# A change to a kernel

A Trainium2 kernel in raw Bass. Each change is traced through the code before it is run; then its result is given, and at the end why.

## The inputs

From the reference program:

~~~python
D_MODEL = 2048
BATCH = 1
SEQ = 256
DEPTH = 1
N_MEM = 256
MEM_HEADS = 4
MEM_HD = 256
BRANCH_WIDTH = 1024
MEM_WIDTH = MEM_HEADS * MEM_HD
HG_HEADS = 8
HG_DK = 128
HG_DV = 128
HG_WIDTH = HG_HEADS * HG_DK
HG_CHUNK = 64
MLA_HEADS = 8
MLA_Q_RANK = 512
MLA_KV_RANK = 512
MLA_NOPE = 128
MLA_ROPE = 64
MLA_V = 128
MLA_QK = MLA_NOPE + MLA_ROPE
MLA_WIDTH = MLA_HEADS * MLA_V
ROPE_THETA = 10000.0
Q_BLOCK = 128
N_BRANCH = 3
D_FF = -(-8 * D_MODEL // (3 * 256)) * 256
ALPHA = (2.0 * DEPTH) ** 0.25
BETA = (8.0 * DEPTH) ** -0.25
LN_EPS = 1e-5
RMS_EPS = 1e-6
IN_SPLITS = (HG_WIDTH, HG_WIDTH, HG_WIDTH, HG_WIDTH, HG_WIDTH,
             MLA_Q_RANK, MLA_KV_RANK, MLA_ROPE, MEM_WIDTH, N_BRANCH * D_MODEL)
IN_WIDTH = sum(IN_SPLITS)
kernel_name = "hybrid_hgrn2_mla_memory_deepnorm_encoder"
_drawn_inputs = setup_inputs
def setup_inputs(seed: int = 0) -> dict:
    key = jax.random.key(seed)
    ks = jax.random.split(key, 24)
    f32 = jnp.float32
    L = DEPTH
    def nrm(k, shape, scale):
        return jax.random.normal(k, shape, f32) * scale
    def gain(k, shape):
        return 1.0 + 0.02 * jax.random.normal(k, shape, f32)
    return {
        "x": nrm(ks[0], (BATCH, SEQ, D_MODEL), 1.0),
        "mem": nrm(ks[1], (BATCH, N_MEM, D_MODEL), 1.0),
        "positions": jnp.tile(jnp.arange(SEQ, dtype=jnp.int32)[None, :], (BATCH, 1)),
        "ln_emb_g": gain(ks[2], (D_MODEL,)),
        "ln_emb_b": nrm(ks[3], (D_MODEL,), 0.02),
        "hgrn_lb_logits": nrm(ks[4], (2, DEPTH + 1, HG_WIDTH), 0.5),
        "w_in": nrm(ks[5], (L, D_MODEL, IN_WIDTH), D_MODEL ** -0.5),
        "hgrn_norm_g": gain(ks[6], (L, HG_DV)),
        "mla_g_cq": gain(ks[7], (L, MLA_Q_RANK)),
        "mla_g_ckv": gain(ks[8], (L, MLA_KV_RANK)),
        "mla_w_uq": nrm(ks[9], (L, MLA_Q_RANK, MLA_HEADS * MLA_QK), MLA_Q_RANK ** -0.5),
        "mla_w_ukv": nrm(ks[10], (L, MLA_KV_RANK, MLA_HEADS * (MLA_NOPE + MLA_V)), MLA_KV_RANK ** -0.5),
        "mem_w_kv": nrm(ks[11], (L, D_MODEL, 2 * MEM_WIDTH), D_MODEL ** -0.5),
        "w_branch": nrm(ks[12], (L, N_BRANCH, BRANCH_WIDTH, D_MODEL), BETA * BRANCH_WIDTH ** -0.5),
        "w_o": nrm(ks[13], (L, D_MODEL, D_MODEL), BETA * D_MODEL ** -0.5),
        "ln1_g": gain(ks[14], (L, D_MODEL)),
        "ln1_b": nrm(ks[15], (L, D_MODEL), 0.02),
        "w_ffn_gate": nrm(ks[16], (L, D_MODEL, D_FF), D_MODEL ** -0.5),
        "w_ffn_up": nrm(ks[17], (L, D_MODEL, D_FF), D_MODEL ** -0.5),
        "w_ffn_down": nrm(ks[18], (L, D_FF, D_MODEL), BETA * D_FF ** -0.5),
        "ln2_g": gain(ks[19], (L, D_MODEL)),
        "ln2_b": nrm(ks[20], (L, D_MODEL), 0.02),
    }
def setup_inputs(seed=0):
    import zlib
    import numpy as np
    out = dict(_drawn_inputs(seed))
    spreads = {}
    factors = {'mem': 3.369,
     'ln_emb_b': 2.709,
     'hgrn_lb_logits': 8.0,
     'hgrn_norm_g': 177.424,
     'mla_g_cq': 8.0,
     'mla_g_ckv': 8.0,
     'mla_w_uq': 3.732,
     'mla_w_ukv': 3.011,
     'mem_w_kv': 3.171,
     'ln1_g': 2.673,
     'ln2_g': 24.731,
     'ln2_b': 24.382,
     'ln1_b': 6.073}
    for name, (base, spread) in spreads.items():
        noise = np.random.default_rng([zlib.crc32(name.encode()), seed]).standard_normal(out[name].shape)
        drawn = base * np.exp(spread * noise) if base else spread * noise
        out[name] = __import__('jax').numpy.asarray(drawn.astype(out[name].dtype))
    for name, factor in factors.items():
        out[name] = (out[name] * factor).astype(out[name].dtype)
    return out
~~~

## The kernel

This version passes the check below. Parts that the changes do not touch are left out, as marked.

~~~python
from contextlib import ExitStack
import numpy as np
import concourse.bass as bass
from concourse import mybir
F32 = mybir.dt.float32
F32R = mybir.dt.float32r
I32 = mybir.dt.int32
ALU = mybir.AluOpType
ACT = mybir.ActivationFunctionType
P = 128
D = 2048
T = 256
TT = T // P
KD = D // P
BW = 1024
NB = BW // P
RANK = 512
KR = RANK // P
HEADS = 8
NOPE, ROPE, VD = 128, 64, 128
# ... lines 21 to 25 left out
ALPHA = 2.0 ** 0.25
LN_EPS, RMS_EPS = 1e-5, 1e-6
MLA_SCALE = float(NOPE + ROPE) ** -0.5
MEM_SCALE = float(MEM_HD) ** -0.5
# ... lines 30 to 33 left out
ROUND = 12582912.0
PHASES = [("mem_k", 8), ("mem_v", 8), ("c_q", 4), ("c_kv", 4), ("f_fw", 8), ("f_bw", 8), ("q_hg", 8), ("i_hg", 8),
          ("uq_nope", 2), ("uq_rope", 1), ("uk", 2), ("uv", 2), ("k_rope", 1), ("q_mem", 8), ("g_hg", 8),
          ("gates", 48), ("branch", 24), ("w_o", 16), ("ffn", 88), ("down", 44)]
FIRST = {}
PIECES = 0
# ... lines 40 to 46 stand in the diff
_g = 0
# ... lines 48 to 54 stand in the diff
STATS_SLOT, NORM_SLOT = 6, 8
CONST_SLOT = 16
LN_SLOT = 11
HG_SLOT, HG_STEPS, PAIRS = FIRST["i_hg"] + 1, 13, 4
HG_END = HG_SLOT + HG_STEPS * PAIRS + 3
ATTN_SLOTS = [FIRST["q_mem"] + 4 + 4 * u for u in range(HEADS)] + [HG_END + 10 + 3 * u for u in range(MEM_HEADS)]
assert ATTN_SLOTS[-1] + 4 < FIRST["branch"]
# ... lines 62 to 67 left out
    def at(self, m):
        assert self.step % m == 0
        return self.c % m
# ... lines 71 to 75 left out
def hg_count(pair, step):
    return 11 * pair + (step if step < 10 else 10)
def encoder_program(nc, stream, mem_t, x, pos, ln_rows, lb_logits, hg_gain, c_gains, inv_freq, identity, level_masks,
# ... lines 79 to 83 left out
    def at(name, kb, shape, dt=F32):
        return nc.alloc_sbuf_tensor_at(name, [P] + shape, dt, offset=base + int(kb * KB))
# ... lines 86 to 88 left out
    act_hi = at("act_hi", 64, [KD, T], F32R)
    act_lo = at("act_lo", 80, [KD, T], F32R)
    ln2_rows = at("ln2_rows", 64, [2, D])
    ident = at("ident", 96, [P])
    masks = at("masks", 96.5, [7, P], I32)
    ones = at("ones", 100, [P])
# ... lines 95 to 97 left out
    small = at("small", 102.5, [256])
    f_fw = at("f_fw", 104, [HEADS, T])
    f_bw = at("f_bw", 112, [HEADS, T])
    q_hg = at("q_hg", 120, [HEADS, T])
    v_hg = at("v_hg", 128, [TT, BW])
# ... lines 103 to 113 left out
    yh_hi = at("yh_hi", 104, [NB, T], F32R)
    yh_lo = at("yh_lo", 112, [NB, T], F32R)
    g_hg = at("g_hg", 128, [HEADS, T])
    q_mem = at("q_mem", 120, [NB, T])
    k_mem = at("k_mem", 128, [NB, T])
    v_mem = at("v_mem", 136, [2, TT, 512])
# ... lines 120 to 126 stand in the diff
    c_lo = at("c_lo", 204, [2 * KR, T], F32R)
    ym_hi = at("ym_hi", 196, [NB, T], F32R)
    ym_lo = at("ym_lo", 204, [NB, T], F32R)
# ... lines 130 to 137 stand in the diff
    mem_raw = at("mem_raw", 164, [KD, T])
    mem_hi = at("mem_hi", 180, [KD, T], F32R)
    mem_lo = at("mem_lo", 196, [KD, T], F32R)
    h_tok = at("h_tok", 104, [TT, D])
    ln0_rows = at("ln0_rows", 120, [2, D])
    gate = at("gate", 176, [3, TT, 512])
    merged = at("merged", 120, [2, TT, 512])
    product = at("product", 128, [TT, 512])
    z = at("z", 196, [TT, D])
# ... lines 147 to 149 left out
    silu = at("silu", 212, [TT, 512])
    ff = at("ff", 216, [TT, 512])
    def cols(a, b):
        return small[:, a:b]
    lbl = small[:, 0:32].rearrange("p (d l h) -> p d l h", d=2, l=2)
    lb = small[:, 32:48].rearrange("p (d h) -> p d h", d=2)
    lb_rest = small[:, 48:64].rearrange("p (d h) -> p d h", d=2)
    lb_max = small[:, 64:80].rearrange("p (d h) -> p d h", d=2)
    hgain = cols(80, 81)
    invf = cols(81, 82)
    cgain = cols(84, 84 + 2 * KR)
    rope_sign = cols(92, 93)
    head_rows = cols(93, 95)
    mv = small[:, 96:100].rearrange("p (t k) -> p t k", t=2)
    rstd = cols(100, 102)
# ... lines 165 to 170 stand in the diff
        side = [ctx.enter_context(nc.psum_tensor(f"side{i}", [P, 512], F32)) for i in range(4)]
        def sem(name):
            return ctx.enter_context(nc.semaphore(name))
        raw_full = [sem(f"raw_full{i}") for i in range(4)]
        h_ready = sem("h_ready")
        l_ready = sem("l_ready")
        piece_used = sem("piece_used")
        pair_free = [sem(f"pair_free{i}") for i in range(2)]
# ... lines 179 to 184 left out
        const_in = sem("const_in")
        ident_in = sem("ident_in")
        ones_set = sem("ones_set")
# ... lines 188 to 193 left out
        turned = sem("turned")
        turned_h = sem("turned_h")
        turned_l = sem("turned_l")
        f_done = sem("f_done")
        lb_diff = sem("lb_diff")
        lb_exp = sem("lb_exp")
# ... lines 200 to 209 stand in the diff
        swapped = sem("swapped")
        rope_turned = sem("rope_turned")
        k_rotated = sem("k_rotated")
        kz_done = sem("kz_done")
        hg_made = sem("hg_made")
        hg_packed_q = sem("hg_packed_q")
# ... lines 216 to 252 left out
        def turn_bank(b, k0):
            if k0 and b >= 6:
                return side[b - 6][:]
            if k0 and b >= 4:
                return pair[(GROUP["w_o"] + 3) % 2][:, b - 4, :]
            return side[b % 4][:]
        def unit_at(n, later):
            return ATTN_SLOTS.index(n - later) if n - later in ATTN_SLOTS else None
        def wait_taken(eng, g):
            g = g if isinstance(g, Nth) else Nth(g)
            eng.wait_ge(pair_free[g.at(2)], g.over(2) + 1)
# ... lines 264 to 267 left out
        def _(sp):
            def phase(name, pattern, **sizes):
                return stream[FIRST[name]:FIRST[name] + dict(PHASES)[name]].rearrange(pattern, **sizes)
            def columns_of_two(n):
                half = 4 * 256
                for name in TWO_BY_256:
                    j = n.c - FIRST[name]
                    if 0 <= j < dict(PHASES)[name]:
# ... lines 276 to 281 stand in the diff
                        else:
                            c, m, q = j // 8, j // 4 % 2, j % 4
                            src = phase(name, "(c h m f) p e -> m f c p h e", h=2, m=2, f=2)[m, q // 2]
                            src = src[c] if n.i is None else src[bass.ds(n.i, 1)].rearrange("o p h e -> p (o h) e")
                        return src[:, :, q % 2 * half:(q % 2 + 1) * half]
            def load(n):
# ... lines 288 to 290 left out
                if part is None:
                    src, dst = stream[n.c] if n.i is None else stream[bass.ds(n.value(), 1)]\
                        .rearrange("o p c -> p (o c)"), raw[:, n.at(4), :]
                else:
                    src, dst = part, raw[:, n.at(4), :].rearrange("p (h c) -> p h c", h=2)
# ... lines 296 to 302 stand in the diff
                    a += 4 * rounds
                for n in range(a, b):
                    load(Nth(n))
            def gain_and_bias(dst, row, r, done):
                sp.dma_start(dst[:, r, :], ln_rows[row + r:row + r + 1, :].to_broadcast([P, D])).then_inc(done, 16)
            for c in range(8):
                two = slice(2 * c, 2 * c + 2)
# ... lines 310 to 315 left out
            for t in range(TT):
# ... lines 317 to 322 left out
            sp.dma_start(ident[:], identity).then_inc(ident_in, 16)
            loads(10, 12)
            sp.dma_start(masks[:], level_masks).then_inc(const_in, 16)
            sp.dma_start(small[:, 0:32], lb_logits).then_inc(const_in, 16)
            sp.dma_start(hgain, hg_gain).then_inc(const_in, 16)
            sp.dma_start(invf, inv_freq).then_inc(const_in, 16)
            sp.dma_start(cgain, c_gains).then_inc(const_in, 16)
            sp.dma_start(cols(92, 95), head_mask).then_inc(const_in, 16)
            sp.dma_start(cos[:].bitcast(I32), pos.to_broadcast([P, T])).then_inc(const_in, 16)
            loads(12, 20)
            sp.wait_ge(h_done, 8)
            for t in range(TT):
# ... lines 335 to 348 left out
            first = FIRST["branch"]
            loads(HG_END + 13, first)
            for k in range(12):
# ... lines 352 to 358 left out
                if k >= 3:
                    wait_taken(sp, GROUP["branch"] + k - 3)
# ... lines 361 to 363 left out
            first = FIRST["w_o"]
# ... lines 365 to 376 left out
            with sp.Fori(0, 11) as i:
                for j in range(8):
                    load(Nth(FIRST["ffn"] + j, i, 8))
# ... lines 380 to 385 left out
            for t in range(TT):
                for c in range(4):
                    part = slice(c * 512, (c + 1) * 512)
                    sp.wait_ge(out_rows, 4 * t + c + 1)
                    sp.dma_start(out[t * P:(t + 1) * P, part], z[:, t, part]).then_inc(out_done, 16)
            sp.wait_ge(out_done, 16 * 4 * TT)
        @block.gpsimd
        def _(pool):
            pool.memset(ones[:], 1.0).then_inc(ones_set, 1)
            def hg_pack_k(p, s):
# ... lines 396 to 401 left out
                if s == 11:
                    pool.wait_ge(hg_taken, hg_count(p, 9) + 1)
                    o = q_hg[:, 2 * p:2 * p + 2, :]
                    pool.tensor_tensor(dst, o, o, ALU.mult).then_inc(hg_packed_k, 1)
# ... lines 406 to 409 left out
                if s == 0:
                    pool.tensor_tensor(dst, pre_c[:], pre_d[:], ALU.add).then_inc(hg_packed_k, 1)
                    return
                w = 1 << (s - 1)
                for hand, src in ((0, pre_c), (1, pre_d)):
                    last = pool.tensor_copy(
# ... lines 416 to 428 stand in the diff
                    hg_pack_k(*now)
        @block.scalar
        def _(act):
            steps = [0]
            def chain(ins):
                steps[0] += 1
                ins.then_inc(act_step, 1)
                act.wait_ge(act_step, steps[0])
            def split_hi(n):
                act.wait_ge(raw_full[n.at(4)], (Nth(n.c // 4, n.i, n.step // 4).value() + 1) * 16)
                act.activation(weight_hi[:, n.at(4), :], raw[:, n.at(4), :], ACT.Copy).then_inc(h_ready, 1)
            def ended(n):
                act.wait_ge(piece_used, n.value() if isinstance(n, Nth) else n)
            def spill_group(n, g, unit, token_major=False):
                ended(n)
                for j in range(2 if token_major else 1):
# ... lines 445 to 447 left out
                    if token_major:
                        src = pair[g % 2][:, j, :]
                        dst = spill[:, w % 4, :]
                    else:
                        src = pair[g % 2][:, :, 0:T]
                        dst = spill[:, w % 4, :].rearrange("p (b t) -> p b t", b=2)
                    ins = act.activation(dst, src, ACT.Copy)
                    if j == (1 if token_major else 0):
                        ins.then_inc(pair_free[g % 2], 1)
                        wait_taken(act, g)
                    else:
                        chain(ins)
                    act.dma_start(scratch[w], spill[:, w % 4, :]).then_inc(spilled[w % 4], 16)
            def take(n, g, dst, func, columns=T):
                ended(n)
                act.activation(dst, pair[g % 2][:, :, 0:columns], func).then_inc(pair_free[g % 2], 1)
            for c in range(8):
                two = slice(2 * c, 2 * c + 2)
                act.wait_ge(mem_in[c], 16)
                act.activation(mem_hi[:, two, :], mem_raw[:, two, :], ACT.Copy).then_inc(mem_h, 1)
# ... lines 468 to 476 left out
            def root(k):
                act.wait_ge(var_ready, k + 1)
                r = rstd[:, k % 2:k % 2 + 1]
                act.activation(r, r, ACT.Sqrt).then_inc(root_ready, 1)
            def turned_part(b, k0):
                act.wait_ge(turned, k0 + b + 1)
                t, k = b // 4, 4 * (b % 4)
                act.activation(act_hi[:, k:k + 4, t * P:(t + 1) * P],
                               turn_bank(b, k0).rearrange("p (k t) -> p k t", k=4), ACT.Copy).then_inc(turned_h, 1)
            def load_table(func):
                act.activation(spare, hgain, func)
            def slot(n):
# ... lines 489 to 491 left out
                if n == CONST_SLOT:
                    act.wait_ge(lb_diff, 1)
                    act.activation(small[:, 0:32], small[:, 0:32], ACT.Exp).then_inc(lb_exp, 1)
# ... lines 495 to 501 left out
                for name, unit, count in (("mem_k", U_KM, 8), ("q_mem", U_QM, 8), ("g_hg", U_G, 8)):
                    j = n - FIRST[name]
                    if 2 <= j <= count and j % 2 == 0:
                        if name == "q_mem" and j == 2:
                            act.wait_ge(kz_done, 1)
                        spill_group(n, GROUP[name] + j // 2 - 1, unit + j // 2 - 1)
                j = n - FIRST["mem_v"]
                if j in (4, 8):
                    spill_group(n, GROUP["mem_v"] + j // 4 - 1, U_VM + 2 * (j // 4 - 1), True)
                j = n - FIRST["gates"]
                if 4 <= j <= 44 and j % 4 == 0:
                    spill_group(n, GROUP["gates"] + j // 4 - 1, U_GATES + 2 * (j // 4 - 1), True)
                for name, dst, func in (("f_fw", f_fw, ACT.Sigmoid), ("f_bw", f_bw, ACT.Sigmoid),
                                        ("q_hg", q_hg, ACT.Silu)):
                    j = n - FIRST[name]
                    if 2 <= j <= 8 and j % 2 == 0:
                        if name == "f_fw" and j == 2:
                            act.wait_ge(h_saved, 32)
                            act.wait_ge(turned, 8)
                        take(n, GROUP[name] + j // 2 - 1, dst[:, j - 2:j, :], func)
                j = n - FIRST["i_hg"]
# ... lines 523 to 539 stand in the diff
                        for b in range(2):
                            two = 2 * (j - 1) + b
                            take(n, GROUP[name] + two, dst[:, 2 * two:2 * two + 2, :], ACT.Copy)
                if n == FIRST["uq_rope"] + 1:
                    for w in range(4):
                        act.wait_ge(spilled[w], 16 * 2)
                    for b in range(2):
                        take(n, GROUP["uq_rope"] + b, rope_x[:, 2 * b:2 * b + 2, :], ACT.Copy)
# ... lines 548 to 550 left out
                if 1 <= j <= 2:
                    take(n, GROUP["uv"] + j - 1, v_mla[:, :, (j - 1) * 512:j * 512], ACT.Copy, 512)
                if n == FIRST["k_rope"] + 1:
                    act.wait_ge(q_rotated, 1)
                    ended(n)
                    g = GROUP["k_rope"]
                    act.activation(rope_x[:, 0, :], pair[g % 2][:, 0, 0:T], ACT.Copy).then_inc(pair_free[g % 2], 1)
# ... lines 558 to 560 left out
                if now and now[1] <= 8:
# ... lines 562 to 566 left out
                    if s == 0:
                        last = act.activation(q_hat[:, k % 2], q_hg[:, 2 * p:2 * p + 2, :], ACT.Copy)
                    else:
                        w = 1 << (s - 1)
                        for hand, src in ((0, pre_b), (1, pre_a)):
                            last = act.activation(
                                q_hat[:, k % 2].rearrange("p h (b e c) -> p (h b) e c", e=2, c=w)[:, :, hand, :],
                                src[:].rearrange("p h (b e c) -> p (h b) e c", e=2, c=w)[:, :, hand, :], ACT.Copy)
                    last.then_inc(hg_packed_q, 1)
                now = hg_at(n, 3)
                if now and now[1] == 11:
                    act.wait_ge(hg_taken, hg_count(*now) + 1)
                    act.activation(hg_rs[:], hg_rs[:], ACT.Sqrt).then_inc(hg_root, 1)
                if n == HG_END + 2:
                    act.wait_ge(g_back, 16)
                    act.activation(g_hg[:], g_hg[:], ACT.Sigmoid).then_inc(g_open, 1)
                if n == HG_END + 4:
                    act.wait_ge(hg_gated, 1)
                    act.activation(yh_hi[:], q_hg[:], ACT.Copy).then_inc(yh_h, 1)
                attention(n)
            def attention(n):
                u = unit_at(n, 1)
                if u is not None:
# ... lines 590 to 592 left out
                    scale = MLA_SCALE if u < HEADS else MEM_SCALE
                    for t in range(TT):
                        last = act.activation(prob[:, t, :], side[2][:, t * T:(t + 1) * T], ACT.Exp,
                                              bias=row_max[:, t:t + 1], scale=scale,
                                              accum_out=row_sum[:, t:t + 1])
                    last.then_inc(exped, 1)
# ... lines 599 to 606 left out
                if u is not None:
                    act.wait_ge(valued, u + 1)
                    if u < HEADS:
                        act.activation(ym_hi[:, u, :], side[3][:, 0:T], ACT.Copy).then_inc(y_h, 1)
# ... lines 611 to 650 left out
            def turned_ff(c):
                for t in range(TT):
                    act.wait_ge(ff_turned, c * 2 + (t + 1))
                    act.activation(ff_hi[:, bass.ds(c * 4, 4), t * P:(t + 1) * P],
                                   side[t][:].rearrange("p (k t) -> p k t", k=4), ACT.Copy).then_inc(ff_h, 1)
            def ffn_columns(i, first):
# ... lines 657 to 660 left out
                for j in range(8):
# ... lines 662 to 664 left out
                    if j == 3:
                        ended(nth(n + 4))
                        wait_taken(act, Nth(g - 1) if first else Nth(g - 1, i, 2))
                        act.activation(silu[:], pair[g % 2][:], ACT.Silu).then_inc(pair_free[g % 2], 1)
# ... lines 669 to 680 left out
        def _(dve):
            steps = [0]
            def chain(ins):
                steps[0] += 1
                ins.then_inc(dve_step, 1)
                dve.wait_ge(dve_step, steps[0])
            def split_lo(n):
                dve.wait_ge(h_ready, (n + 1).value())
                dve.tensor_tensor(weight_lo[:, n.at(4), :], raw[:, n.at(4), :], weight_hi[:, n.at(4), :].bitcast(F32),
                                  ALU.subtract).then_inc(l_ready, 1)
# ... lines 691 to 700 left out
            def row_stats(k, last):
# ... lines 702 to 704 left out
                dve.tensor_scalar(rstd[:, t:t + 1], mv[:, t, 1:2], LN_EPS, None, ALU.add).then_inc(var_ready, 1)
# ... lines 706 to 709 left out
            def norm_part(t, c, src, rows, done):
# ... lines 711 to 714 left out
                dve.scalar_tensor_tensor(out=v, in0=v, scalar=rstd[:, t:t + 1], in1=rows[:, 1, part], op0=ALU.mult,
                                         op1=ALU.add).then_inc(done, 1)
# ... lines 717 to 723 left out
            def lower_bounds(first):
                if first:
                    dve.wait_ge(const_in, 16 * 7)
                    chain(dve.tensor_tensor(lb_max, lbl[:, :, 0, :], lbl[:, :, 1, :], ALU.max))
                    for layer in range(2):
                        ins = dve.tensor_tensor(lbl[:, :, layer, :], lbl[:, :, layer, :], lb_max, ALU.subtract)
                    ins.then_inc(lb_diff, 1)
# ... lines 731 to 736 left out
            def angles():
# ... lines 738 to 747 left out
                dve.tensor_scalar(turns, turns, -1.0, float(np.pi / 2), ALU.mult, ALU.add).then_inc(angle, 1)
            def rotate(dst, blocks, k):
# ... lines 750 to 753 left out
                dve.tensor_tensor(other, other, s, ALU.mult).then_inc(rope_turned, 1)
                dve.wait_ge(rope_turned, k + 1)
                return dve.scalar_tensor_tensor(out=dst, in0=other, scalar=rope_sign, in1=x, op0=ALU.mult, op1=ALU.add)
            def hg_make(p, s):
# ... lines 758 to 764 left out
                if s == 0:
                    if p == 0:
                        for g in (2, 3):
                            wait_taken(dve, GROUP["q_hg"] + g)
# ... lines 769 to 772 left out
                    dve.tensor_tensor(pre_b[:], q_hg[:, hs, :], f_bw[:, hs, :], ALU.mult).then_inc(hg_made, 1)
# ... lines 774 to 779 left out
                def totals(tot, f):
                    if s == 2:
                        return f[:, hs, :].rearrange("p h (b e) -> p (h b) e", e=2)
                    at_ = 2 * T - 4 * T // w
# ... lines 784 to 787 left out
                for a, hand, tot, f in ((pre_a, 1, tot_fw, f_fw), (pre_b, 0, tot_bw, f_bw),
                                        (pre_c, 0, tot_fw, f_fw), (pre_d, 1, tot_bw, f_bw)):
                    by = totals(tot, f)[:, :, 1 - hand:2 - hand].to_broadcast([P, 2 * n, w])
                    last = dve.tensor_tensor(blocks(a, hand), blocks(a, hand), by, ALU.mult)
                if s < 8:
                    at_ = 2 * T - 4 * T // (2 * w)
                    for tot, f in ((tot_fw, f_fw), (tot_bw, f_bw)):
                        pairs = totals(tot, f)
                        flat = tot[:].rearrange("p h t -> p (h t)")
                        last = dve.tensor_tensor(flat[:, at_:at_ + 2 * n], pairs[:, :, 0], pairs[:, :, 1], ALU.mult)
                last.then_inc(hg_made, 1)
            def hg_take(p, s):
# ... lines 800 to 802 left out
                bank = side[k % 2]
# ... lines 804 to 809 left out
                elif s <= 7:
                    mask = masks[:, s - 1:s, :].to_broadcast([P, 4, P])
                    dve.copy_predicated(att[:].rearrange("p h m t -> p (h m) t"), mask,
                                        bank[:].rearrange("p (b t) -> p b t", b=4)).then_inc(hg_taken, 1)
# ... lines 814 to 818 left out
                else:
                    dve.tensor_scalar(hg_rs[:], bank[:].rearrange("p (h t) -> p h t", h=2), 1.0 / P, RMS_EPS, ALU.mult,
                                      ALU.add).then_inc(hg_taken, 1)
# ... lines 822 to 827 left out
            def attention(n):
                u = unit_at(n, 1)
                if u is not None:
# ... lines 831 to 834 left out
                    scale = MLA_SCALE if u < HEADS else MEM_SCALE
                    dve.tensor_scalar(row_max, row_max, -scale, None, ALU.mult).then_inc(maxed, 1)
                u = unit_at(n, 2)
                if u is not None:
                    dve.wait_ge(exped, u + 1)
                    chain(dve.reciprocal(row_sum, row_sum))
                    for t in range(TT):
                        last = dve.tensor_scalar(prob[:, t, :], prob[:, t, :], row_sum[:, t:t + 1], None, ALU.mult)
                    last.then_inc(p_done, 1)
            def attention_lo(n):
                u = unit_at(n, 4)
                if u is not None:
# ... lines 847 to 850 left out
                    else:
                        b = 2 * (u - HEADS)
                        dve.tensor_tensor(yc_lo[:, b:b + 2, :], side[3][:].rearrange("p (k t) -> p k t", k=2),
                                          yc_hi[:, b:b + 2, :].bitcast(F32), ALU.subtract).then_inc(y_l, 1)
            def slot(n):
# ... lines 856 to 866 left out
                if n in (STATS_SLOT, STATS_SLOT + 1):
                    t = n - STATS_SLOT
                    dve.wait_ge(x_in[t], 16)
                    for c in range(4):
                        last = part_stats(t, c, h_tok)
                    row_stats(t, last)
# ... lines 873 to 887 left out
                for d, (name, f) in enumerate((("f_fw", f_fw), ("f_bw", f_bw))):
                    j = n - FIRST[name]
                    if 2 <= j <= 8 and j % 2 == 0:
                        wait_taken(dve, GROUP[name] + j // 2 - 1)
                        for h in (j - 2, j - 1):
                            last = dve.tensor_scalar(f[:, h, :], f[:, h, :], lb_rest[:, d, h:h + 1], lb[:, d, h:h + 1],
# ... lines 894 to 915 stand in the diff
                    dve.wait_ge(trig, 2)
                    rotate(q_rope[:], 4, 0).then_inc(q_rotated, 1)
                if n == FIRST["k_rope"] + 2:
                    wait_taken(dve, GROUP["k_rope"])
                    rotate(rope_x[:, 1:2, :], 1, 1).then_inc(k_rotated, 1)
                    dve.wait_ge(k_rotated, 1)
                    for h in range(2):
                        last = dve.tensor_scalar(k_rope[:, h, :], rope_x[:, 1, :], head_rows[:, h:h + 1], None, ALU.mult)
                    last.then_inc(kz_done, 1)
                if n == HG_END + 3:
                    dve.wait_ge(g_open, 1)
                    dve.wait_ge(hg_normed, 4)
                    dve.tensor_tensor(q_hg[:], q_hg[:], g_hg[:], ALU.mult).then_inc(hg_gated, 1)
                if n == HG_END + 5:
                    dve.wait_ge(yh_h, 1)
                    dve.tensor_tensor(yh_lo[:], q_hg[:], yh_hi[:].bitcast(F32), ALU.subtract).then_inc(yh_l, 1)
                attention_lo(n)
            for n in range(1, FIRST["branch"]):
                slot(n)
            n = FIRST["branch"]
            split_lo(Nth(n + LOOK))
            g0 = GROUP["branch"]
            def lo_of_merged(c):
                for t in range(TT):
                    dve.wait_ge(merged_h, 2 * c + t + 1)
                    hi = act_hi[:, 4 * c:4 * c + 4, t * P:(t + 1) * P]
                    dve.tensor_tensor(act_lo[:, 4 * c:4 * c + 4, t * P:(t + 1) * P],
                                      side[(2 * c + t) % 4][:].rearrange("p (k t) -> p k t", k=4), hi.bitcast(F32),
                                      ALU.subtract).then_inc(merged_l, 1)
            for k in range(12):
# ... lines 946 to 955 left out
                dve.tensor_tensor(dst, pair[group % 2][:], gate[:, k % 3], ALU.mult).then_inc(pair_free[group % 2], 1)
                wait_taken(dve, group)
                if b:
                    dve.tensor_tensor(acc, acc, product[:], ALU.add).then_inc(merge_part if b == 1 else merged_sum, 1)
# ... lines 960 to 962 left out
            def residual(g, c):
                zc = z[:, :, c * 512:(c + 1) * 512]
                dve.scalar_tensor_tensor(out=zc, in0=zc, scalar=ALPHA, in1=pair[g % 2][:], op0=ALU.mult, op1=ALU.add)\
                   .then_inc(pair_free[g % 2], 1)
                wait_taken(dve, g)
                for t in range(TT):
                    last = part_stats(t, c, z)
                return last
            def last_residual(g, k):
                t = k % 2
                zc = z[:, t, 3 * 512:4 * 512]
                ins = dve.scalar_tensor_tensor(out=zc, in0=zc, scalar=ALPHA, in1=pair[g % 2][:, t, :], op0=ALU.mult,
# ... lines 975 to 977 left out
                else:
                    ins.then_inc(pair_free[g % 2], 1)
# ... lines 980 to 1011 left out
            def lo_of_ff(c):
                for t in range(TT):
                    dve.wait_ge(ff_h, c * 2 + (t + 1))
                    dst = bass.ds(c * 4, 4)
                    dve.tensor_tensor(ff_lo[:, dst, t * P:(t + 1) * P],
                                      side[t][:].rearrange("p (k t) -> p k t", k=4),
                                      ff_hi[:, dst, t * P:(t + 1) * P].bitcast(F32), ALU.subtract).then_inc(ff_l, 1)
            def ffn_columns(i, first):
# ... lines 1020 to 1027 left out
                wait_taken(dve, Nth(g) if first else Nth(g, i, 2))
                dve.tensor_tensor(ff[:], pair[(g + 1) % 2][:], silu[:], ALU.mult).then_inc(pair_free[(g + 1) % 2], 1)
# ... lines 1030 to 1053 left out
        def _(pe):
# ... lines 1055 to 1060 left out
            def features(n, out, width, column, kts, k0, hi, lo, first, last, parts=None):
                w_hi = weight_hi[:, n.at(4), :].rearrange("p (k c) -> p k c", c=width)
                w_lo = weight_lo[:, n.at(4), :].rearrange("p (k c) -> p k c", c=width)
                for k in range(kts):
# ... lines 1065 to 1070 left out
                    mm = pe.matmul(out, w_lo[:, k, f], hi[:, a, :], start=False, stop=last and k == kts - 1)
                return mm
            def tokens(n, g, k0, hi, lo, first, last, tiles=(0, 1)):
# ... lines 1074 to 1078 left out
                for t in tiles:
                    out = pair[g % 2][:, t, :].rearrange("p (h c) -> p h c", h=2)
                    for k in range(4):
# ... lines 1082 to 1084 left out
                        mm = pe.matmul(out, lo[:, k0 + k, tok], w_hi[:, k, :], start=False, stop=last and k == 3)
                return mm
            def f_piece(n, g, half, hi, lo, halves=2, parts=None, between=None):
# ... lines 1088 to 1090 left out
                for b in range(2):
                    mm = features(n, pair[g.at(2)][:, b, 0:T], 256, b * P, 8, 8 * half, hi, lo, half == 0,
# ... lines 1093 to 1095 left out
                mm.then_inc(piece_used, 1)
            def t_piece(n, g, quarter, quarters, hi, lo, between=None):
# ... lines 1098 to 1100 left out
                first, last = quarter == 0, quarter == quarters - 1
                if between:
                    tokens(n, g, 4 * quarter, hi, lo, first, last, (0,))
                    between()
                    mm = tokens(n, g, 4 * quarter, hi, lo, first, last, (1,))
                else:
                    mm = tokens(n, g, 4 * quarter, hi, lo, first, last)
                mm.then_inc(piece_used, 1)
            def tile_by_tile(n, g, count, quarters, hi, lo, between=None):
                for t in range(TT):
                    for q in range(quarters - count, quarters):
                        m = n - quarters + q
                        mm = tokens(Nth(m), g, 4 * q, hi, lo, q == 0, q == quarters - 1, (t,))
                        if t == 1:
                            mm.then_inc(piece_used, 1)
                            if between:
                                between(q)
                    if t == 0:
                        mm.then_inc(tile_summed, 1)
            def four_blocks(n, g, hi, lo, k0):
                begin(n)
                for b in range(4):
                    if b % 2 == 0:
                        begin_group(g + b // 2)
                    mm = features(n, pair[(g + b // 2) % 2][:, b % 2, 0:T], 512, b * P, 4, k0, hi, lo, True, True)
                mm.then_inc(piece_used, 1)
            def turn(b, src, k0, rows):
# ... lines 1128 to 1135 left out
                for j in range(4):
                    mm = pe.transpose(turn_bank(b, k0)[:, j * P:(j + 1) * P], src[:, t, (k + j) * P:(k + j + 1) * P],
                                      ident[:])
                mm.then_inc(turned, 1)
            def hg_multiply(p, s):
# ... lines 1141 to 1143 left out
                bank = side[k % 2]
                if k >= 2:
                    pe.wait_ge(hg_taken, k - 1)
                if s <= 8:
                    pe.wait_ge(hg_packed_q, 9 * p + s + 1)
                    pe.wait_ge(hg_packed_k, 10 * p + s + 1)
                    for h in range(2):
                        for m in range(TT):
                            keys = m if s < 8 else 1 - m
                            mm = pe.matmul(bank[:, (2 * h + m) * P:(2 * h + m + 1) * P],
                                           k_hat[:, k % 2, h, keys * P:(keys + 1) * P],
                                           q_hat[:, k % 2, h, m * P:(m + 1) * P], start=True, stop=True)
                elif s == 9:
                    pe.wait_ge(hg_taken, k)
                    for h in range(2):
                        for m in range(TT):
                            o = bank[:, (2 * h + m) * P:(2 * h + m + 1) * P]
                            v = slice((2 * p + h) * VD, (2 * p + h + 1) * VD)
                            pe.matmul(o, v_hg[:, m, v], att[:, h, m, :], start=True, stop=False)
                            mm = pe.matmul(o, v_hg[:, 1 - m, v], att_x[:, h, m, :], start=False, stop=True)
                else:
                    pe.wait_ge(hg_packed_k, 10 * (p + 1))
                    mm = pe.matmul(bank[:], ones[:], k_hat[:, k % 2].rearrange("p h t -> p (h t)"), start=True,
                                   stop=True)
                mm.then_inc(hg_mult, 1)
            def attention(n):
                u = unit_at(n, 2)
                if u is not None:
# ... lines 1172 to 1174 left out
                    for k in range(2):
                        for t in range(TT):
                            at_ = k * T + t * P
                            mm = pe.transpose(side[3][:, at_:at_ + P], prob[:, t, k * P:(k + 1) * P], ident[:])
                    mm.then_inc(p_turned, 1)
                u = unit_at(n, 3)
                if u is not None:
                    pe.wait_ge(pt_done, u + 1)
                    if u < HEADS:
                        for k in range(2):
                            mm = pe.matmul(side[3][:, 0:T], v_mla[:, k, u * VD:(u + 1) * VD], prob_t[:, k, :],
                                           start=k == 0, stop=k == 1)
                    else:
                        for b in range(2):
                            f = (2 * (u - HEADS) + b) * P
                            for k in range(2):
                                mm = pe.matmul(side[3][:, b * T:(b + 1) * T],
                                               v_mem[:, f // 512, k, f % 512:f % 512 + P], prob_t[:, k, :],
                                               start=k == 0, stop=k == 1)
                    mm.then_inc(valued, 1)
                u = unit_at(n, 0)
# ... lines 1196 to 1202 stand in the diff
                        pe.wait_ge(mem_back, 48)
                    for t in range(TT):
                        out, tok = side[2][:, t * T:(t + 1) * T], slice(t * P, (t + 1) * P)
                        if u < HEADS:
                            pe.matmul(out, q_nope[:, u, tok], k_nope[:, u, :], start=True, stop=False)
                            mm = pe.matmul(out, q_rope[:, u // 2, tok], k_rope[:, u % 2, :], start=False, stop=True)
                        else:
                            for j in range(2):
                                b = 2 * (u - HEADS) + j
                                mm = pe.matmul(out, q_mem[:, b, tok], k_mem[:, b, :], start=j == 0, stop=j == 1)
                    mm.then_inc(scored, 1)
            def after(n):
                if LN_SLOT <= n < LN_SLOT + 4:
# ... lines 1216 to 1229 stand in the diff
                attention(n)
            def f_phase(name, count, hi, lo):
                for j in range(count):
                    n = FIRST[name] + j
                    parts = mem_l if name == "mem_k" and j < 2 else None
                    f_piece(Nth(n), Nth(GROUP[name] + j // 2), j % 2, hi, lo, parts=parts)
                    after(n)
            def t_phase(name, count, quarters, hi, lo):
                for j in range(count):
                    n = FIRST[name] + j
                    t_piece(Nth(n), GROUP[name] + j // quarters, j % quarters, quarters, hi, lo)
                    after(n)
# ... lines 1242 to 1249 stand in the diff
            f_piece(Nth(FIRST["f_fw"] + 2), Nth(GROUP["f_fw"] + 1), 0, act_hi, act_lo)
            f_piece(Nth(FIRST["f_fw"] + 3), Nth(GROUP["f_fw"] + 1), 1, act_hi, act_lo)
            with pe.Fori(0, 5) as i:
                for j in range(4):
                    f_piece(Nth(FIRST["f_fw"] + 4 + j, i, 4), Nth(GROUP["f_fw"] + 2 + j // 2, i, 2), j % 2, act_hi,
                            act_lo)
            t_phase("i_hg", 8, 4, act_hi, act_lo)
            for name, c in (("uq_nope", 0), ("uq_rope", 0), ("uk", 1)):
                pe.wait_ge(c_lo_done, c + 1)
                for j in range(GROUPS[name] // 2):
                    n = FIRST[name] + j
                    four_blocks(Nth(n), GROUP[name] + 2 * j, c_hi, c_lo, KR * c)
                    after(n)
            for j in range(2):
                n = FIRST["uv"] + j
                begin_group(GROUP["uv"] + j)
                tokens(Nth(n), GROUP["uv"] + j, KR, c_hi, c_lo, True, True).then_inc(piece_used, 1)
                after(n)
# ... lines 1268 to 1270 left out
            features(n, pair[GROUP["k_rope"] % 2][:, 0, 0:T], P, 0, KD, 0, act_hi, act_lo, True, True)\
                .then_inc(piece_used, 1)
            after(n.c)
            f_phase("q_mem", 8, act_hi, act_lo)
            f_phase("g_hg", 8, act_hi, act_lo)
            t_phase("gates", 48, 4, act_hi, act_lo)
            pe.wait_ge(yh_l, 1)
            pe.wait_ge(y_l, UNITS_ATTN)
            def turn_tokens(src, bank):
                for j in range(4):
                    mm = pe.transpose(bank[:, j * P:(j + 1) * P], src[:, j * P:(j + 1) * P], ident[:])
                return mm
            def turn_merged(c):
                pe.wait_ge(merged_sum, c + 1)
                for t in range(TT):
                    if c >= 2:
                        pe.wait_ge(merged_l, 2 * c + t - 3)
                    turn_tokens(merged[:, c % 2, t, :], side[(2 * c + t) % 4]).then_inc(m_turned, 1)
# ... lines 1289 to 1311 left out
            def turn_ff(c):
                pe.wait_ge(pair_free[(GROUP["ffn"] + 1) % 2], Nth(GROUP["ffn"] + 1).over(2) + 1 + c)
                for t in range(TT):
                    turn_tokens(ff[:, t, :], side[t]).then_inc(ff_turned, 1)
# ... lines 1316 to 1338 left out
    at, begin = 0, {}
# ... lines 1340 to 1424 left out
~~~

## The check

Each version is built for the chip and then run in the instruction-level simulator with its race detector on. The run must end, and the outputs must be finite and agree with the reference within bounds. A version can fail by a data race, a semaphore race, a deadlock, NaN or inf, wrong values, a read of memory that it has not written, or a refusal by the build. The simulator fills memory that was never written with NaN and refuses most reads of bytes that still belong to an earlier tile. The race detector takes semaphore waits and drains, with what follows from them, as order. Queue order serves between TensorE's matmuls and transposes, except in the row-tile case below; on another engine it does not order a compute instruction's write after an earlier compute instruction's read, whatever the distance. It also counts as data races, when nothing orders them, two engines on one PSUM bank and 32-partition quadrant, reads included; two matmuls from different row tiles of one tiling mode into one bank and quadrant; and two Pool instructions in which different Q7 cores both read or both write the same 16 partitions, the cores being counted from each operand's start partition. A wait on an engine's compute instruction covers its earlier compute instructions. Most reads of SBUF or PSUM bytes last written under another tensor's name are refused, padding included.

## Change 1, to the kernel above

~~~diff
--- before.py
+++ after.py
@@ -40,7 +40,7 @@
 for _name, _count in PHASES:
     FIRST[_name] = PIECES
     PIECES += _count
-GROUPS = {"mem_k": 4, "mem_v": 2, "q_mem": 4, "g_hg": 4, "f_fw": 4, "f_bw": 4, "q_hg": 4, "i_hg": 2, "c_q": 2, "c_kv": 2,
+GROUPS = {"mem_k": 4, "mem_v": 2, "q_mem": 4, "g_hg": 4, "f_fw": 4, "f_bw": 4, "q_hg": 4, "i_hg": 2, "c_q": 1, "c_kv": 1,
           "uq_nope": 4, "uq_rope": 2, "uk": 4, "uv": 2, "k_rope": 1, "gates": 12, "branch": 12, "w_o": 4, "ffn": 22,
           "down": 4}
 GROUP = {}
@@ -48,7 +48,7 @@
 for _name, _count in PHASES:
     GROUP[_name] = _g
     _g += GROUPS[_name]
-TWO_BY_256 = ("gates", "branch", "ffn")
+TWO_BY_256 = ("c_q", "c_kv", "gates", "branch", "ffn")
 U_KM, U_VM, U_QM, U_G, U_GATES = 0, 4, 8, 12, 16
 LOOK = 2
 UNITS = U_GATES + 24
@@ -120,7 +120,7 @@
     q_nope = at("q_nope", 160, [HEADS, T])
     q_rope = at("q_rope", 168, [4, T])
     k_nope = at("k_nope", 172, [HEADS, T])
-    c_raw = at("c_raw", 180, [2 * KR, T])
+    c_tok = at("c_tok", 180, [2, TT, RANK])
     k_rope = at("k_rope", 180, [2, T])
     v_mla = at("v_mla", 188, [TT, BW])
     c_hi = at("c_hi", 196, [2 * KR, T], F32R)
@@ -130,8 +130,7 @@
     yc_hi = at("yc_hi", 160, [NB, T], F32R)
     yc_lo = at("yc_lo", 168, [NB, T], F32R)
     spill = at("spill", 212, [4, 512])
-    c_sq = at("c_sq", 136, [KR, T])
-    c_rs = at("c_rs", 140, [T])
+    c_sq = at("c_sq", 136, [RANK])
     rope_x = at("rope_x", 212, [4, T])
     rope_swapped = at("rope_swapped", 216, [4, T])
     prob = at("prob", 220, [2, T])
@@ -165,6 +164,7 @@
     row_max = cols(104, 106)
     row_sum = cols(106, 108)
     spare = cols(108, 109)
+    c_ss = small[:, 110:114].rearrange("p (j t) -> p j t", j=2)
     stats = small[:, 128:176].rearrange("p (t c k) -> p t c k", t=2, c=4)
     with ExitStack() as ctx:
         pair = [ctx.enter_context(nc.psum_tensor(f"pair{i}", [P, 2, 512], F32)) for i in range(2)]
@@ -200,10 +200,11 @@
         angle = sem("angle")
         trig = sem("trig")
         c_squared = sem("c_squared")
-        c_summed = sem("c_summed")
         c_var = sem("c_var")
         c_root = sem("c_root")
+        c_inverse = sem("c_inverse")
         c_scaled = sem("c_scaled")
+        c_turned = sem("c_turned")
         c_hi_done = sem("c_hi_done")
         c_lo_done = sem("c_lo_done")
         q_rotated = sem("q_rotated")
@@ -276,6 +277,9 @@
                         if name == "gates":
                             c, b, q = j // 12, j // 4 % 3, j % 4
                             src = phase(name, "(c h b f) p e -> c b f p h e", h=2, b=3, f=2)[c, b, q // 2]
+                        elif name in ("c_q", "c_kv"):
+                            q = j
+                            src = phase(name, "(h f) p e -> f p h e", h=2)[q // 2]
                         elif name == "branch":
                             c, b, q = j // 6, j // 2 % 3, j % 2
                             src = phase(name, "(c h b) p e -> c b p h e", h=2, b=3)[c, b]
@@ -296,7 +300,7 @@
                 sp.dma_start(dst, src).then_inc(raw_full[n.at(4)], 16)
             def loads(a, b):
                 rounds = (b - a) // 4
-                if rounds > 1 and b <= FIRST["gates"]:
+                if rounds > 1 and (b <= FIRST["c_q"] or FIRST["f_fw"] <= a and b <= FIRST["gates"]):
                     with sp.Fori(0, rounds) as i:
                         for j in range(4):
                             load(Nth(a + j, i, 4))
@@ -416,13 +420,6 @@
                         dst.rearrange("p h (b e c) -> p (h b) e c", e=2, c=w)[:, :, hand, :],
                         src[:].rearrange("p h (b e c) -> p (h b) e c", e=2, c=w)[:, :, hand, :])
                 last.then_inc(hg_packed_k, 1)
-            for j in range(2):
-                for g in range(2):
-                    wait_taken(pool, GROUP["c_q"] + 2 * j + g)
-                if j:
-                    pool.wait_ge(c_summed, j)
-                c = c_raw[:, KR * j:KR * (j + 1), :]
-                pool.tensor_tensor(c_sq[:], c, c, ALU.mult).then_inc(c_squared, 1)
             for n in range(HG_SLOT, HG_END + 1):
                 now = hg_at(n, 0)
                 if now:
@@ -523,17 +520,28 @@
                 if j in (4, 8):
                     c = j // 4 - 1
                     take(n, GROUP["i_hg"] + c, v_hg[:, :, c * 512:(c + 1) * 512], ACT.Copy, 512)
-                j = n - FIRST["c_q"]
-                if 2 <= j <= 8 and j % 2 == 0:
-                    take(n, GROUP["c_q"] + j // 2 - 1, c_raw[:, j - 2:j, :], ACT.Copy)
                 for j in range(2):
-                    if n == FIRST["c_q"] + 5 + 4 * j:
+                    first, bank = FIRST["c_q"] + 4 * j, pair[(GROUP["c_q"] + j) % 2]
+                    if n == first + 4:
+                        ended(n)
+                        for t in range(TT):
+                            ins = act.activation(c_sq[:], bank[:, t, :], ACT.Square, accum_out=c_ss[:, j, t:t + 1])
+                            if t == 0:
+                                chain(ins)
+                        ins.then_inc(c_squared, 1)
                         act.wait_ge(c_var, j + 1)
-                        act.activation(c_rs[:], c_rs[:], ACT.Sqrt).then_inc(c_root, 1)
-                    if n == FIRST["c_q"] + 6 + 4 * j:
-                        act.wait_ge(c_scaled, j + 1)
-                        act.activation(c_hi[:, KR * j:KR * (j + 1), :], c_raw[:, KR * j:KR * (j + 1), :], ACT.Copy)\
-                           .then_inc(c_hi_done, 1)
+                        act.activation(c_ss[:, j, :], c_ss[:, j, :], ACT.Sqrt).then_inc(c_root, 1)
+                    if n == first + 5:
+                        act.wait_ge(c_inverse, j + 1)
+                        for t in range(TT):
+                            act.activation(c_tok[:, j, t, :], bank[:, t, :], ACT.Copy, scale=c_ss[:, j, t:t + 1])\
+                               .then_inc(c_scaled if t == 0 else pair_free[(GROUP["c_q"] + j) % 2], 1)
+                    if n == first + 6:
+                        act.wait_ge(c_turned, j + 1)
+                        act.wait_ge(const_in, 16 * 7)
+                        for k in range(KR):
+                            act.activation(c_hi[:, KR * j + k, :], side[2 + k // 2][:, k % 2 * T:(k % 2 + 1) * T],
+                                           ACT.Copy, scale=cgain[:, KR * j + k:KR * j + k + 1]).then_inc(c_hi_done, 1)
                 for name, dst in (("uq_nope", q_nope), ("uk", k_nope)):
                     j = n - FIRST[name]
                     if 1 <= j <= 2:
@@ -894,22 +902,22 @@
                                                      ALU.mult, ALU.add)
                         last.then_inc(f_done, 1)
                 for j in range(2):
-                    if n == FIRST["c_q"] + 5 + 4 * j:
-                        dve.wait_ge(c_summed, j + 1)
-                        dve.tensor_scalar(c_rs[:], side[2][:, 0:T], 1.0 / RANK, RMS_EPS, ALU.mult, ALU.add)\
+                    first = FIRST["c_q"] + 4 * j
+                    if n == first + 4:
+                        dve.wait_ge(c_squared, j + 1)
+                        dve.tensor_scalar(c_ss[:, j, :], c_ss[:, j, :], 1.0 / RANK, RMS_EPS, ALU.mult, ALU.add)\
                            .then_inc(c_var, 1)
-                    if n == FIRST["c_q"] + 6 + 4 * j:
                         dve.wait_ge(c_root, j + 1)
-                        chain(dve.reciprocal(c_rs[:], c_rs[:]))
-                        for b in range(KR * j, KR * (j + 1)):
-                            last = dve.scalar_tensor_tensor(out=c_raw[:, b, :], in0=c_raw[:, b, :],
-                                                            scalar=cgain[:, b:b + 1], in1=c_rs[:],
-                                                            op0=ALU.mult, op1=ALU.mult)
-                        last.then_inc(c_scaled, 1)
-                        s = slice(KR * j, KR * (j + 1))
-                        dve.wait_ge(c_hi_done, j + 1)
-                        dve.tensor_tensor(c_lo[:, s, :], c_raw[:, s, :], c_hi[:, s, :].bitcast(F32), ALU.subtract)\
-                           .then_inc(c_lo_done, 1)
+                        dve.reciprocal(c_ss[:, j, :], c_ss[:, j, :]).then_inc(c_inverse, 1)
+                    if n == first + 6:
+                        for k in range(KR):
+                            b = KR * j + k
+                            dve.wait_ge(c_hi_done, b + 1)
+                            last = dve.scalar_tensor_tensor(out=c_lo[:, b, :],
+                                                            in0=side[2 + k // 2][:, k % 2 * T:(k % 2 + 1) * T],
+                                                            scalar=cgain[:, b:b + 1], in1=c_hi[:, b, :].bitcast(F32),
+                                                            op0=ALU.mult, op1=ALU.subtract)
+                        last.then_inc(c_lo_done, 1)
                 if n == FIRST["uq_rope"] + 2:
                     for b in range(2):
                         wait_taken(dve, GROUP["uq_rope"] + b)
@@ -1196,7 +1204,7 @@
                 if u is not None:
                     if u == 0:
                         pe.wait_ge(kz_done, 1)
-                        pe.wait_ge(c_var, 2)
+                        pe.wait_ge(c_lo_done, 2)
                     else:
                         pe.wait_ge(exped, u)
                     if u == HEADS:
@@ -1216,14 +1224,17 @@
                     for b in (2 * (n - LN_SLOT), 2 * (n - LN_SLOT) + 1):
                         turn(b, h_tok, 0, h_done)
                 for j in range(2):
-                    if n == FIRST["c_q"] + 4 + 4 * j:
-                        pe.wait_ge(ones_set, 1)
-                        pe.wait_ge(c_squared, j + 1)
+                    if n == FIRST["c_q"] + 5 + 4 * j:
+                        pe.wait_ge(c_scaled, j + 1)
+                        wait_taken(pe, GROUP["c_q"] + j)
                         if j:
-                            pe.wait_ge(c_var, j)
-                        for b in range(KR):
-                            mm = pe.matmul(side[2][:, 0:T], ones[:], c_sq[:, b, :], start=b == 0, stop=b == KR - 1)
-                        mm.then_inc(c_summed, 1)
+                            pe.wait_ge(c_lo_done, j)
+                        for k in range(KR):
+                            for t in range(TT):
+                                at_ = k % 2 * T + t * P
+                                mm = pe.transpose(side[2 + k // 2][:, at_:at_ + P], c_tok[:, j, t, k * P:(k + 1) * P],
+                                                  ident[:])
+                        mm.then_inc(c_turned, 1)
                 now = hg_at(n, 1)
                 if now:
                     hg_multiply(*now)
@@ -1242,8 +1253,9 @@
             f_phase("mem_k", 8, mem_hi, mem_lo)
             t_phase("mem_v", 8, 4, mem_hi, mem_lo)
             pe.wait_ge(turned_l, 8)
-            f_phase("c_q", 4, act_hi, act_lo)
-            f_phase("c_kv", 4, act_hi, act_lo)
+            t_phase("c_q", 4, 4, act_hi, act_lo)
+            t_phase("c_kv", 4, 4, act_hi, act_lo)
+            pe.wait_ge(ones_set, 1)
             f_piece(Nth(FIRST["f_fw"]), Nth(GROUP["f_fw"]), 0, act_hi, act_lo)
             after(FIRST["f_fw"])
             f_piece(Nth(FIRST["f_fw"] + 1), Nth(GROUP["f_fw"]), 1, act_hi, act_lo)
~~~

### Trace

**Step 1. The hunks in order.**
- `GROUPS`: c_q and c_kv drop from 2 to 1 each. `TWO_BY_256` gains both names.
- SBUF: `c_raw` (180) becomes `c_tok` `[2, TT, RANK]`, `c_sq` (136) shrinks, and `c_rs` goes.
- `c_ss` takes `small` columns 110 to 114.
- Semaphores: `c_summed` goes; `c_inverse` and `c_turned` come.
- SP: a new weight view for c_q and c_kv, and a narrower condition for the load loop.
- Pool: the squaring block goes.
- ACT: Square with `accum_out`, Sqrt, a scaled copy to `c_tok`, and four gain copies from `side[2]`/`side[3]` to `c_hi`.
- DVE: variance, reciprocal, and four `c_lo` operations that read `side[2]`/`side[3]`.
- PE: `attention` waits `c_lo_done` instead of `c_var`; `after` now transposes at `FIRST["c_q"] + 5 + 4 * j`; `t_phase` replaces `f_phase`; `ones_set` is waited on later.

**Step 2. Numbers.** From `PHASES`, `FIRST` gives c_q 16, c_kv 20, f_fw 24, f_bw 32. Groups are mem_k 0 to 3, mem_v 4 and 5, c_q 6, c_kv 7, f_fw 8. Later groups move by two, so their parity is kept. Pair 0 has served groups 0, 2 and 4 by then, which is three increments. `wait_taken(pe, 6)` needs 4, and the t=1 scaled copy supplies the fourth. c_kv on pair 1 works the same way with groups 1, 3, 5 and 7.

**Step 3. Do the weights arrive in the right order?** The old `f_piece` gave piece j the feature half j//2 and the K half j%2, so the stream index is 2h+f. The new view `"(h f) p e -> f p h e"` with `[q // 2]` selects K half q//2 and both feature halves. Columns `q % 2 * half` with half = 1024 select four k-tiles of 256. The shape is [P, 2, 1024], matching the `"p (h c) -> p h c"` destination. `loads(12, 20)` fails both arms of the new condition (20 > 16 and 12 < 24) and is unrolled, so `n.i` is None there. How `tokens` views the weight stands in left-out lines; gates feeds it the same layout.

**Step 4. Space and old contents.** `c_tok` is 2·2·512·4 = 8 KiB, 180 to 188, as `c_raw` was. `mem_hi` covers 180 to 196, and its PE reads end with piece 15; the ACT write of `c_tok` follows `ended(20)`. `c_sq` is 2 KiB from 136, and `ln0_rows` ends at 136. Columns 110 to 114 of `small` lie between `spare` (108 to 109) and `stats` (128). No printed overlap remains.

**Step 5. Statistics for j=0.** ACT at slot 20 calls `ended(20)`, squares `bank[:, 0, :]`, chains, squares `bank[:, 1, :]`, and increments `c_squared`. DVE at slot 20 waits for 1 and writes `c_ss`, then increments `c_var`. ACT takes the root and DVE waits `c_root`, inverts, and increments `c_inverse`. ACT at slot 21 waits for that before using `c_ss` as `scale`. Every handover has a semaphore. The rewrite of `c_sq` for j=1 follows the `c_var` wait, which implies that the t=1 square ended. That chain is closed.

**Step 6. Transposes for j=0.** `t_phase("c_kv", ...)` calls `after(21)`. There PE waits `c_scaled` 1 for t=0 and `wait_taken(pe, 6)` for t=1, so both halves of `c_tok` are written. k=0,1 fill columns 0 to 511 of `side[2]`, and k=2,3 fill `side[3]`. Earlier readers of those banks ended under `pe.wait_ge(turned_l, 8)`. The last transpose increments `c_turned`.

**Step 7. Can ACT and DVE meet in one side bank at slot 22?** ACT waits `c_turned` 1 and then issues four copies with no wait between them:
`act.activation(c_hi[:, KR * j + k, :], side[2 + k // 2][...], ACT.Copy, scale=...).then_inc(c_hi_done, 1)`.
- k=0 reads `side[2]` columns 0 to 255 and raises `c_hi_done` to 1.
- k=1 reads `side[2]` columns 256 to 511.

DVE for k=0 runs `dve.wait_ge(c_hi_done, b + 1)` with b=0, so it waits for 1. It then reads `side[2]` columns 0 to 255 as `in0`.

That read is ordered after ACT's k=0 but not against ACT's k=1. ACT waits for nothing from DVE inside the loop. Both read all 128 partitions of one 2 KiB bank. The columns are disjoint, but the Trainium skill's PSUM page counts the collision per bank and quadrant, ScalarE reads against VectorE reads included, and advises guarding by bank rather than by address. The check counts reads as well. The same happens in `side[3]` between ACT's k=3 and DVE's k=2. No printed line orders these pairs, whatever the schedule. ACT's copy starts as soon as its queue reaches it, just when DVE is released, so the two are likely to overlap in time too.

**Step 8. Are the j=1 transposes reached?** They need `after(25)`, since 16 + 5 + 4 = 25. `t_phase` calls `after` for 16 to 23. Then come `f_piece(24)`, `after(FIRST["f_fw"])` which is 24, and `f_piece(25)`. The last hunk covers old lines 1242 to 1249 and ends with that piece; the next printed line is the piece for `FIRST["f_fw"] + 2`. The loop that follows has no `after` either. The old matmuls used slot 24, which was called.

So `c_turned` stays at 1. ACT at slot 26 runs `act.wait_ge(c_turned, j + 1)` with 2 and never leaves it; DVE at slot 26 waits `c_hi_done` 5. PE soon starves for split weights. This is a certain hang, four slots after step 7.

**Step 9. Remaining places.** The new operands are legal by engine: ACT and DVE may read PSUM, and the DVE operation has one PSUM tensor input, the other being in SBUF. `cgain` is covered on ACT by `const_in` 112, which counts seven DMAs, and on DVE through `c_hi_done`. The removed Pool block strands no wait, since ACT now increments `c_squared`; `c_summed` has no remaining printed use. `ones_set` is still waited on before the HG matmul with `ones`.

**Step 10. Weighing.** Two faults stand. The unordered ACT and DVE reads of `side[2]` come at slot 22, for j=0, on every schedule. The hang comes at slot 26, because the second transposes are never issued. The bank conflict is executed before anything stalls, so a detector working during the run should meet it first. The forecast is a data race, with deadlock the close alternative should the detector report only at the end of a run.

Verdict before the run: it fails with a data race (chance of passing: 2 in 100).

### Result

The version failed with a data race.

~~~text
PsumBankConflict: PSUM bank conflict (core 0): DVE READ(side2) and the earlier Activation READ(side2) both use PSUM bank 6, partitions 0-31, and nothing orders them: the earlier instruction is Activation instruction #69 and engine DVE is only synchronized with Activation instructions through #68.
Prior Instruction I-999 : ACT Activation out=[dt.float32r@c_hi_89_set+256:[[2048, 128], [1, 256]]] in=[dt.float32@side2_set+256:[[512, 128], [1, 256]], 0, dt.float32@small_61_set+85:[[256, 128], [1, 1]], 0] func=ActivationFunctionType.Copy  update:S[c_hi_done]++1
Current Instruction I-2207 : DVE TensorScalarPtr wait:S[c_hi_done]>=1 out=[dt.float32r@c_lo_90_set:[[2048, 128], [1, 256]]] in=[dt.float32@side2_set:[[512, 128], [1, 256]], dt.float32@small_61_set+84:[[256, 128], [1, 1]], dt.float32@c_hi_89_set:[[2048, 128], [1, 256]]] op0=AluOpType.mult reverse0=False op1=AluOpType.subtract reverse1=False apply_transpose=False is_tensor_scalar_addr=False is_scalar_tensor_tensor=True is_tensor_tensor_scan=False negate_second_output=False 
~~~

## Trying a fix

Step 7 found this: Activation #69, reading side2 at +256, is ACT's k=1 copy. I-2207 is DVE's k=0, whose `c_hi_done` >= 1 covers only #68. Each bank needs both ACT reads counted. Step 8's missing `after(25)` needs mending too.

~~~diff
--- before.py
+++ after.py
@@ -913,5 +913,5 @@
                         for k in range(KR):
                             b = KR * j + k
-                            dve.wait_ge(c_hi_done, b + 1)
+                            dve.wait_ge(c_hi_done, KR * j + 2 * (k // 2) + 2)
                             last = dve.scalar_tensor_tensor(out=c_lo[:, b, :],
                                                             in0=side[2 + k // 2][:, k % 2 * T:(k % 2 + 1) * T],
@@ -1260,4 +1260,5 @@
             after(FIRST["f_fw"])
             f_piece(Nth(FIRST["f_fw"] + 1), Nth(GROUP["f_fw"]), 1, act_hi, act_lo)
+            after(FIRST["f_fw"] + 1)
             f_piece(Nth(FIRST["f_fw"] + 2), Nth(GROUP["f_fw"] + 1), 0, act_hi, act_lo)
             f_piece(Nth(FIRST["f_fw"] + 3), Nth(GROUP["f_fw"] + 1), 1, act_hi, act_lo)
~~~

DVE now waits for 2, 4, 6 and 8, so ACT has left a side bank before DVE enters it. `after(25)` issues only the j=1 transposes. Its waits are fed by ACT slot 25 and by DVE slot 22, and neither needs a later piece. The j=1 writes follow `c_lo_done` 1. The remaining risk is memory reuse or group waits in left-out lines that the early stop hid; a pass is expected. Chance of passing: 85 in 100.

The patched version passed the check.

The run confirms both hunks together, not on a chip; neither was tested alone. The patch cures the fault: DVE enters a side bank once both ACT reads of it are counted. That `after(25)` issues "only the j=1 transposes", and that neither feeding slot "needs a later piece", rest partly on left-out lines. The printed lines show no other place to mend.

## Why change 1 failed

The deciding rule comes from the check's statement: two engines on one PSUM bank and quadrant need an order between them, reads included, even at disjoint columns. The starting kernel had no such pair: ACT copied `c_raw` from SBUF, and in this block only DVE read `side[2]`.

The second fault has its own rule: a wait is met only if the increment it counts is issued, and the j=1 transposes needed a call of `after` for slot 25.

The Trainium skill's PSUM page measured overlapping ScalarE and VectorE reads as raising `PSUM_COLLISION` and mostly returning wrong data, so a chip would be harmed when they overlap, which is likely here (not run).

The trace in hindsight. The forecast was right, and step 7 decided it. Step 4's "No printed overlap remains" is false as worded: `k_rope` (from 180) and `gate` (176 to 188) share bytes with `c_tok`, and `v_mem` (from 136) shares bytes with `c_sq`. The result did not turn on them, and the patched version passes with the same addresses. The recount agrees: groups 6 and 7, a threshold of 4 on the pair, slots 22 and 26, and 7 constant DMAs giving 112. Step 8's second fault follows from the printed lines; the hang itself was not run, since the patched version has the missing call. The result settles step 10's doubt: the data race was what was reported, not the deadlock. Step 3 left the view inside `tokens` to left-out lines; the patched version's pass, with that view unchanged, settles it for the check.

To carry over. When two engines access the same PSUM bank and quadrant, even in disjoint columns and even if both only read, check that every pair of their accesses is ordered, one way or the other. A wait that covers only the piece with the same index leaves the other engine's next piece in that bank unordered, unless something else orders it. When a step moves to a later slot, check that the issuing engine still calls its hook for that slot.
